# A change to a kernel

A Trainium2 kernel in Tile. Each change is traced through the code before it is run; then its result is given, and at the end why.

## The inputs

From the reference program:

~~~python
D_MODEL = 1024
BATCH = 1
SEQ = 512
DEPTH = 2
HEAD_DIM = 64
A_HEADS = 16
A_WIDTH = A_HEADS * HEAD_DIM
DILATED_PAIRS = ((128, 1), (512, 4), (2048, 16))
B_HEADS = D_MODEL // (2 * HEAD_DIM)
B_QK_WIDTH = 2 * B_HEADS * HEAD_DIM
B_V_DIM = 2 * HEAD_DIM
B_WIDTH = B_HEADS * B_V_DIM
IN_WIDTHS = (A_WIDTH, A_WIDTH, A_WIDTH, A_WIDTH,
             B_QK_WIDTH, B_QK_WIDTH, B_WIDTH, B_WIDTH,
             D_MODEL, D_MODEL)
IN_TOTAL = sum(IN_WIDTHS)
ROPE_THETA = 500000.0
ROPE_DIM = HEAD_DIM // 4
Q_BLOCK = 128
RMS_EPS = 1e-6
SUBLN_EPS = 1e-5
NEG = -1e30
kernel_name = 'hybrid_dilated_diff_gated_trunk'
_drawn_inputs = setup_inputs
def setup_inputs(seed: int = 0) -> dict:
    key = jax.random.key(seed)
    ks = jax.random.split(key, 16)
    f32 = jnp.float32
    x = jax.random.normal(ks[0], (BATCH, SEQ, D_MODEL), f32)
    norm_w = 1.0 + 0.02 * jax.random.normal(ks[1], (DEPTH, D_MODEL), f32)
    w_in = jax.random.normal(ks[2], (DEPTH, D_MODEL, IN_TOTAL), f32) * D_MODEL ** -0.5
    lambda_q1 = 0.1 * jax.random.normal(ks[3], (DEPTH, HEAD_DIM), f32)
    lambda_k1 = 0.1 * jax.random.normal(ks[4], (DEPTH, HEAD_DIM), f32)
    lambda_q2 = 0.1 * jax.random.normal(ks[5], (DEPTH, HEAD_DIM), f32)
    lambda_k2 = 0.1 * jax.random.normal(ks[6], (DEPTH, HEAD_DIM), f32)
    subln_w = 1.0 + 0.02 * jax.random.normal(ks[7], (DEPTH, B_V_DIM), f32)
    w_proj_a = jax.random.normal(ks[8], (DEPTH, A_WIDTH, D_MODEL), f32) * A_WIDTH ** -0.5
    w_proj_b = jax.random.normal(ks[9], (DEPTH, B_WIDTH, D_MODEL), f32) * B_WIDTH ** -0.5
    w_out = jax.random.normal(ks[10], (DEPTH, D_MODEL, D_MODEL), f32) * D_MODEL ** -0.5
    final_norm_w = 1.0 + 0.02 * jax.random.normal(ks[11], (D_MODEL,), f32)
    return {'x': x, 'norm_w': norm_w, 'w_in': w_in,
            'lambda_q1': lambda_q1, 'lambda_k1': lambda_k1,
            'lambda_q2': lambda_q2, 'lambda_k2': lambda_k2,
            'subln_w': subln_w, 'w_proj_a': w_proj_a, 'w_proj_b': w_proj_b,
            'w_out': w_out, 'final_norm_w': final_norm_w}
def setup_inputs(seed=0):
    import zlib
    import numpy as np
    out = dict(_drawn_inputs(seed))
    spreads = {}
    factors = {'norm_w': 3.663, 'subln_w': 8.0, 'final_norm_w': 2.828}
    for name, (base, spread) in spreads.items():
        noise = np.random.default_rng([zlib.crc32(name.encode()), seed]).standard_normal(out[name].shape)
        drawn = base * np.exp(spread * noise) if base else spread * noise
        out[name] = jnp.asarray(drawn.astype(out[name].dtype))
    for name, factor in factors.items():
        out[name] = (out[name] * factor).astype(out[name].dtype)
    return out
~~~

## The kernel

This version passes the check below. Parts that the changes do not touch are left out, as marked.

~~~python
import math
from contextlib import ExitStack
import numpy as np
import concourse.bass as bass
import concourse.tile as tile
from concourse import mybir
from concourse._compat import with_exitstack
F32 = mybir.dt.float32
F32R = mybir.dt.float32r
AF = mybir.ActivationFunctionType
OP = mybir.AluOpType
PSUM = bass.MemoryType.PSUM
DRAM = bass.MemoryType.DRAM
P = 128
T = 512
D = 1024
NB = 8
DEPTH = 2
HD = 64
SCALE = HD ** -0.5
BIG = 1e30
SWAP = [(i ^ 8) if i < 16 else i for i in range(32)]
def bits(ap):
    return ap.bitcast(F32)
@with_exitstack
def trunk_kernel(ctx: ExitStack, tc: tile.TileContext, x, xtok, ws, norm_w, subln_w, final_w, lams, negb, rope,
                 ident_in, out):
    nc = tc.nc
    fix = ctx.enter_context(tc.tile_pool(name="fix", bufs=1))
    blk = ctx.enter_context(tc.tile_pool(name="blk", bufs=32))
    wpool = ctx.enter_context(tc.tile_pool(name="wpool", bufs=3))
    att = ctx.enter_context(tc.tile_pool(name="att", bufs=2))
    tmp = ctx.enter_context(tc.tile_pool(name="tmp", bufs=10))
    small = ctx.enter_context(tc.tile_pool(name="small", bufs=4))
    psj = ctx.enter_context(tc.tile_pool(name="psj", bufs=3, space=PSUM))
    pss = ctx.enter_context(tc.tile_pool(name="pss", bufs=2, space=PSUM))
    pst = ctx.enter_context(tc.tile_pool(name="pst", bufs=2, space=PSUM))
    pso = ctx.enter_context(tc.tile_pool(name="pso", bufs=1, space=PSUM))
    dram = ctx.enter_context(tc.tile_pool(name="dram", bufs=1, space=DRAM))
    x1_dram = dram.tile([4, P, 2, T], F32, name="x1_dram")
    pa_dram = dram.tile([DEPTH, 4, P, D], F32, name="pa_dram")
    g_dram = dram.tile([DEPTH, 2, 4, P, D], F32, name="g_dram")
    v_dram = dram.tile([DEPTH, 2, 8, P, 4, P], F32, name="v_dram")
    yb_dram = dram.tile([DEPTH, 6, P, 2, T], F32, name="yb_dram")
    def b4(name):
        return blk.tile([P, 2, T], F32R, tag="b4", name=name)
    def f4(name):
        return blk.tile([P, 2, T], F32, tag="b4", name=name)
    def t2(name):
        return tmp.tile([P, T], F32, tag="t2", name=name)
    chunks, loads = plan()
    preps, need, first_prep, first_load = [], [], [], []
    n = 0
    for c, ch in enumerate(chunks):
        first_prep.append(len(preps))
        first_load.append(n)
        if ch[0] == "S":
            preps += [(c, i) for i in range(14)]
            need += [n + k for k in (3, 4, 4, 4, 5, 6, 6, 6)] + [n + 8] * 6
            n += 8
        else:
# ... lines 62 to 64 left out
            n += m
    raw, whi, wlo = {}, {}, {}
    n_load = [0]
    n_prep = [0]
    quarters = {}
    def load_to(i):
        while n_load[0] < min(i, len(loads)):
            j = n_load[0]
            if loads[j][0] == "add":
                n_load[0] += 1
                continue
            raw[j] = f4(f"raw{j}")
            to = raw[j].rearrange("p a t -> p (a t)")
            nc.sync.dma_start(to, ws[j])
            n_load[0] += 1
    def split(j, src):
        whi[j] = wpool.tile([P, 1024], F32R, tag="whi", name=f"whi{j}")
        wlo[j] = wpool.tile([P, 1024], F32R, tag="wlo", name=f"wlo{j}")
        nc.scalar.activation(whi[j], src, AF.Copy)
        nc.vector.tensor_tensor(wlo[j], src, bits(whi[j]), OP.subtract)
    def flat(t):
        return t.rearrange("p a t -> p (a t)")
    def sum_of(c, name, p, of, add):
        t = quarters[c, name, p] = f4(f"{name}_{c}{p}")
        nc.scalar.activation(flat(t), flat(of), AF.Copy, scale=-1.0)
        nc.gpsimd.dma_start(out=flat(t), in_=add, accum_op=OP.add)
    def stage_S(c, p):
        l0 = first_load[c]
        load_to(l0 + p + 1)
        quarters[c, "11", p] = raw.pop(l0 + p)
        sum_of(c, "T1", p, quarters[c, "11", p], ws[l0 + 6 + p])
    def prep_S(j, c, i):
        l0, q, p = first_load[c], quarters, i % 2
        if i < 2:
            q[c, "22", p] = raw.pop(l0 + 2 + p)
        elif i in (6, 7):
            q[c, "21", p] = raw.pop(l0 + 4 + p)
        name = ("11", "T1", "T2", "21", "T3", "22", "21")[i // 2]
        split(j, flat(q[c, name, p]))
        if i < 2:
            sum_of(c, "T3", p, q[c, "22", p], ws[l0 + 6 + p])
        elif i < 4:
            q[c, "T2", p] = f4(f"T2_{c}{p}")
            nc.vector.tensor_tensor(q[c, "T2", p], q[c, "T1", p], q[c, "22", p], OP.subtract)
        elif i in (8, 9):
            nc.vector.tensor_tensor(q[c, "21", p], q[c, "21", p], q[c, "T2", p], OP.add)
    def prep_to(i):
        while n_prep[0] <= min(i, len(preps) - 1):
            j = n_prep[0]
            c, k = preps[j]
# ... lines 115 to 117 left out
            else:
                split(j, flat(raw.pop(first_load[c] + k)))
            n_prep[0] += 1
            load_to(need[min(j + 3, len(need) - 1)])
            if j + 2 < len(preps):
                c, k = preps[j + 2]
                if chunks[c][0] == "S" and k < 2:
                    stage_S(c, k)
    chunk_no = [0]
    def next_chunk(what):
        c = chunk_no[0]
        chunk_no[0] += 1
        assert chunks[c][1] == what, (chunks[c], what)
        return c, first_prep[c]
    nw = fix.tile([P, DEPTH, NB], F32, name="nw")
    nc.sync.dma_start(nw, norm_w)
    ident = fix.tile([P, P], F32, name="ident")
    sw_in = fix.tile([P, DEPTH], F32, name="sw_in")
    nbt = fix.tile([P, 2, T], F32, name="nbt")
    ct = fix.tile([P, T], F32, name="ct")
    st = fix.tile([P, T], F32, name="st")
    rb = fix.tile([P, T], F32, name="rb")
    mhalf = fix.tile([P, 4], F32, name="mhalf")
    nc.vector.memset(mhalf, -0.5)
    pt0 = fix.tile([P, 2, 512], F32R, name="pt0")
    pt1 = fix.tile([P, 2, 640], F32R, name="pt1")
    pt2 = fix.tile([P, 2, 256], F32R, name="pt2")
    nc.gpsimd.memset(bits(pt1[:, :, 0:128]), 0.0)
    st_ = {"y": {}, "z": {}, "v": {}, "qk": {}}
    def h_block(layer, k, src):
        if k % 2 == 0 and (layer, k // 2) not in st_["hf"]:
            st_["hf"][layer, k // 2] = f4(f"hf{layer}{k // 2}")
        f = st_["hf"][layer, k // 2][:, k % 2]
        nc.scalar.activation(f, src, AF.Copy, scale=nw[:, layer, k:k + 1])
        h = b4(f"h{layer}_{k}")
        nc.vector.tensor_copy(h[:, 0], f)
        nc.vector.tensor_tensor(h[:, 1], f, bits(h[:, 0]), OP.subtract)
        st_["hnew"][k] = h
    LO, HI = slice(0, 256), slice(256, 512)
# ... lines 157 to 171 left out
    def h_split(layer, names):
        for name in names:
            for j in range(2):
                t = st_["sf"][name, j].rearrange("p k t -> p (k t)")
                s = b4(f"{name}_{layer}{j}")
                nc.scalar.activation(s[:, 0], t, AF.Copy)
                nc.vector.tensor_tensor(s[:, 1], t, bits(s[:, 0]), OP.subtract)
                st_["s"][name, j] = s
    def inv_sqrt(r, ps, scale, eps):
        nc.vector.tensor_scalar(r, ps[:, 0:4], scale, eps, OP.mult, OP.add)
        nc.gpsimd.tensor_tensor(r, r, mhalf, OP.pow)
    def square(layer, tb, c, src):
        if "ss" not in st_:
            st_["ss"] = small.tile([P, 2, 4], F32, tag="ssum", name=f"ss{layer}", bufs=2)
        ss = st_["ss"]
        scr = tmp.tile([P, T], F32, tag="t2", name=f"scr{layer}{tb}{c}")
        nc.scalar.activation(scr, src, AF.Square, accum_out=ss[:, c, tb:tb + 1])
    def rstd_cols():
        ss = st_.pop("ss")
        r = small.tile([P, 4], F32, tag="rstd", name="rstd", bufs=2)
        nc.vector.tensor_tensor(r, ss[:, 0], ss[:, 1], OP.add)
        inv_sqrt(r, r, 1.0 / D, 1e-6)
        st_["rcol"] = r
    def layer_tables():
        ps = pst.tile([P, T], F32, tag="t", name="ps_rb")
        for tb in range(4):
            nc.tensor.transpose(ps[:, tb * P:(tb + 1) * P], st_["rcol"][:, tb:tb + 1].to_broadcast([P, P]), ident)
        nc.scalar.activation(rb, ps, AF.Copy)
        nc.gpsimd.tensor_tensor(ct, rb, ct, OP.mult)
        nc.gpsimd.tensor_tensor(st, rb, st, OP.mult)
    def proj_T(what, rhs, evac, pool=None, tag="pj"):
        steps = []
        c, j0 = next_chunk(what)
        hold = {}
        def step(b, k):
            if b == 0 and k == 0:
                prep_to(j0 + 2)
            if k == 0:
                hold[b] = (pool or psj).tile([P, T], F32, tag=tag, name=f"pj{c}_{b}")
# ... lines 211 to 222 left out
        return steps
    def tok3(ps, hh, hl, wi, o, n, first, last):
        w_h, w_l = whi[wi][:, o:o + n], wlo[wi][:, o:o + n]
        nc.tensor.matmul(ps, hh, w_h, start=first, stop=False, skip_group_check=True)
        nc.tensor.matmul(ps, hh, w_l, start=False, stop=False, skip_group_check=True)
        nc.tensor.matmul(ps, hl, w_h, start=False, stop=last, skip_group_check=True)
    def proj_V(what, lhs, evac):
        steps = []
        c, j0 = next_chunk(what)
        hold = {}
        def step(tb, k):
            if tb == 0 and k == 0:
                prep_to(j0 + 2)
            if k == 0:
                hold[tb] = psj.tile([P, T], F32, tag="pj", name=f"pv{c}_{tb}")
            hb, t = lhs(k), slice(tb * P, tb * P + P)
            tok3(hold[tb][:, :256], hb[:, 0, t], hb[:, 1, t], j0 + k // 4, 256 * (k % 4), 256, k == 0, k == 7)
            if tb == 3 and k == 3:
                prep_to(j0 + 3)
            if k == 7:
                evac(tb, hold.pop(tb))
        for tb in range(4):
            for k in range(8):
                steps.append((360, lambda tb=tb, k=k: step(tb, k)))
        return steps
    ring = [0]
    def bank(name):
        ring[0] += 1
        pool, tag = (psj, "pj") if ring[0] % 5 < 3 else (pss, "s")
        return pool.tile([P, T], F32, tag=tag, name=name)
    def proj_W(what, lhs, evac):
        steps = []
        c, j0 = next_chunk(what)
        hold = {}
        def step(k, tb):
            if tb == 0 and k % 2 == 0:
                prep_to(j0 + k // 2 + 2)
            if k == 0:
                hold[tb] = bank(f"pw{c}_{tb}")
            hb, t = lhs(k), slice(tb * P, tb * P + P)
            tok3(hold[tb], hb[:, 0, t], hb[:, 1, t], j0 + k // 2, 512 * (k % 2), 512, k == 0, k == 7)
            if k == 7:
                evac(tb, hold.pop(tb))
# ... lines 266 to 269 left out
    def proj_S(what, evac, hook=None):
        steps = []
        c, j0 = next_chunk(what)
        X, Y, Z, cp = {}, {}, {}, {}
        def operand(i, kk, a):
            if i in (0, 3, 6):
                hb = st_["h"][kk + (0, 4)[i > 0]]
                o = 128 * a + (256 if i == 6 else 0)
            else:
                hb = st_["s"][{1: "S1", 2: "S2", 4: "S3", 5: "S4"}[i], kk // 2]
                o = 256 * (kk % 2) + 128 * a
            return hb[:, 0, o:o + P], hb[:, 1, o:o + P]
        def keep(name, ps, a):
            cp[name, a] = t2(f"{name}_{c}{a}")
            nc.scalar.activation(cp[name, a], ps, AF.Copy)
        def add(name, ps, a):
            t = cp.pop((name, a))
            nc.vector.tensor_tensor(t, ps, t, OP.add)
            return t
        def done(i, a):
            if i == 0:
                keep("c1", X[a], a)
            elif i == 1:
                keep("c5", Y[a], a)
            elif i == 2:
                keep("c2", X[a], a)
            elif i == 3:
                evac(a, 0, add("c1", Z.pop(a), a))
            elif i == 4:
                evac(2 + a, 1, add("c5", X[a], a))
            elif i == 5:
                evac(a, 1, add("c2", Y.pop(a), a))
            else:
                evac(2 + a, 0, X.pop(a))
        def step(i, kk, a):
            if a == 0 and kk % 2 == 0:
                prep_to(j0 + 2 * i + kk // 2 + 2)
            if kk == 0:
                if i == 0:
                    X[a] = pss.tile([P, T], F32, tag="s", name=f"X{c}_{a}")
                elif i == 1:
                    Y[a] = psj.tile([P, T], F32, tag="pj", name=f"Y{c}_{a}")
                elif i == 3:
                    Z[a] = pst.tile([P, T], F32, tag="t", name=f"Z{c}_{a}")
                if hook:
                    hook(i, a)
            ps = (X, Y, X, Z, X, Y, X)[i][a]
            hh, hl = operand(i, kk, a)
            tok3(ps, hh, hl, j0 + 2 * i + kk // 2, 512 * (kk % 2), 512, kk == 0 and i in (0, 1, 3),
                 kk == 3 and i in (3, 5, 6))
            if kk == 3:
                done(i, a)
        for i in range(7):
            for kk in range(4):
                for a in range(2):
                    steps.append((683, lambda i=i, kk=kk, a=a: step(i, kk, a)))
        return steps
    def hrhs(k):
        return st_["h"][k]
    def move(to, of):
        nc.sync.dma_start(bits(to), bits(of))
    def ev_qk(key):
        def f(b, ps):
            sw = t2(f"sw{key}{b}")
            nc.vector.stream_shuffle(sw, ps, SWAP)
            r = t2(f"rot{key}{b}")
            nc.vector.tensor_tensor(r, ps, ct, OP.mult)
            nc.gpsimd.tensor_tensor(sw, sw, st, OP.mult)
            nc.vector.tensor_tensor(r, r, sw, OP.add)
            hl = b4(f"hl{key}{b}")
            f_ = -SCALE if b == 0 else 1.0
            nc.scalar.activation(hl[:, 1], r, AF.Copy, scale=f_)
            nc.vector.scalar_tensor_tensor(hl[:, 0], r, f_, bits(hl[:, 1]), OP.mult, OP.subtract)
            if b == 0:
                qx = b4(f"qx{key}")
                for half in range(2):
                    mine = slice(64 * half, 64 * half + 64)
                    move(qx[0:64, half], hl[mine, 1])
                    move(qx[64:128, half], hl[mine, 0])
                st_["qk"][key] = [qx]
            else:
                for half in range(2):
                    kx = b4(f"kx{key}{half}")
                    mine = slice(64 * half, 64 * half + 64)
                    move(kx[0:64], hl[mine])
                    move(kx[64:128, 0], hl[mine, 1])
                    move(kx[64:128, 1], hl[mine, 0])
                    st_["qk"][key].append(kx)
        return f
    def ev_v(layer, br):
        def f(tb, half, src):
            v = t2(f"v{layer}{br}{tb}{half}") if (tb >= 2 and half == 0) else src
            nc.scalar.activation(v, src, AF.Copy, scale=st_["rcol"][:, tb:tb + 1])
            to = v_dram[layer, br, 4 * half:4 * half + 4, :, tb].rearrange("u p c -> p u c")
            nc.sync.dma_start(to, v.rearrange("p (u c) -> p u c", u=4))
        return f
    def load_v(key, store):
        store["vf"] = t2(f"vf{key}").rearrange("p (t c) -> p t c", t=4)
        nc.sync.dma_start(store["vf"], v_dram[key[0], key[1], key[2]])
    def split_v(key, store):
        n = 2 if key[1] == 0 else 1
        f = store["vf"].rearrange("p t (h d) -> p t h d", h=n)
        v = b4(f"vt{key}")
        vv = flat(v).rearrange("p (t h s d) -> p t h s d", t=4, h=n, s=2)
        nc.scalar.activation(vv[:, :, :, 0], f, AF.Copy)
        nc.vector.tensor_tensor(vv[:, :, :, 1], f, bits(vv[:, :, :, 0]), OP.subtract)
        store["v"] = flat(v).rearrange("p (t c) -> p t c", t=4)
    def ev_gate(layer, which):
        def f(tb, half, src):
            g = t2(f"g{layer}{which}{tb}{half}") if (tb >= 2 and half == 0) else src
            nc.scalar.activation(g, src, AF.Sigmoid, scale=st_["rcol"][:, tb:tb + 1])
            nc.sync.dma_start(g_dram[layer, which, tb, :, T * half:T * half + T], g)
        return f
    def ev_z(key):
        def f(b, ps):
            if b == 0:
                st_["z"][key] = att.tile([P, 2, T], F32, tag="z", name=f"z{key}")
            z = st_["z"][key]
            nc.vector.tensor_tensor(z[:, b], ps, rb, OP.mult)
            if b == 1:
                nc.scalar.activation(z, z, AF.Silu)
        return f
    def s_steps(key, half, br, store):
        qx, kx = st_["qk"][key][0], st_["qk"][key][1 + half]
        mn = small.tile([P, 4], F32, tag="mn", name=f"mn{key}{half}")
        den = small.tile([P, 4], F32, tag="den", name=f"den{key}{half}")
        pr = store["p", half] = []
        store["den", half] = den
        def s(i):
            n = (i + 1) * P
            ps = pss.tile([P, T], F32, tag="s", name=f"s{key}{half}{i}")
            q = qx[:, half, i * P:(i + 1) * P]
            if i == 1:
                p = att.tile([P, n], F32, tag="p1", bufs=3, name=f"p{key}{half}1")
            else:
                if i == 0:
                    store["pt", half] = f4(f"p{key}{half}").rearrange("p a t -> p (a t)")
                c = (896, 0, 512, 0)[i]
                p = store["pt", half][:, c:c + n]
            bias = nbt[:, br, 384 - 128 * i:512]
            if i == 0:
                nc.tensor.matmul(ps[:, :2 * P], q, kx[:, :, :P], start=True, stop=True)
                nc.vector.tensor_tensor(p, ps[:, :P], bias, OP.add)
                bias = p
                ps = ps[:, P:]
            else:
                nc.tensor.matmul(ps[:, :n], q, kx[:, 0, :n], start=True, stop=False)
                nc.tensor.matmul(ps[:, :n], q, kx[:, 1, :n], start=False, stop=True)
            nc.vector.tensor_tensor_reduce(p, ps[:, :n], bias, 1.0, 3e38, OP.add, OP.min, mn[:, i:i + 1])
            nc.scalar.activation(p, p, AF.Exp, bias=mn[:, i:i + 1], scale=-1.0, accum_out=den[:, i:i + 1])
            pr.append(p)
        return [(520, lambda i=i: s(i)) for i in range(4)]
    def t_steps(key, pr):
        def t(which):
            ps = pst.tile([P, T], F32, tag="t", name=f"t{key}{which}")
            if which == 0:
                todo = [(0, i, i * P) for i in range(4)]
                n, dst = 512, pt0[:, :, 0:512]
            elif which == 1:
                todo = [(3, 3, 0)] + [(1, i, i * P) for i in range(1, 4)]
                n, dst = 512, pt1[:, :, 128:640]
            else:
                todo = [(2, 2, 0), (2, 3, P)]
                n, dst = 256, pt2[:, :, 0:256]
            for j, i, c in todo:
                nc.tensor.transpose(ps[:, c:c + P], pr[i][:, j * P:(j + 1) * P], ident)
            nc.scalar.activation(dst[:, 0], ps[:, :n], AF.Copy)
            nc.vector.tensor_tensor(dst[:, 1], ps[:, :n], bits(dst[:, 0]), OP.subtract)
        return [(440, lambda w=w: t(w)) for w in range(3)]
    def pt_rhs(j, s):
        return [pt0[:, s, 0:512], pt1[:, s, 256:640], pt2[:, s, 0:256], pt1[:, s, 0:256]][j]
    def pt_block(j, i, s):
        t, c = ((pt0, i * P), (pt1, 256 + (i - 1) * P), (pt2, (i - 2) * P), (pt1, P))[j]
        return t[:, s, c:c + P]
    COL = [0, 128, 256, 256]
    def a_pair(layer, u):
        key = (layer, 0, u)
        store = {}
        def norm(half):
            r = small.tile([P, 4], F32, tag="r", name=f"r{key}{half}")
            nc.vector.reciprocal(r, store["den", half])
            for i in range(4):
                p = store["p", half][i]
                nc.scalar.activation(p, p, AF.Copy, scale=r[:, i:i + 1])
        def pv(half):
            o = pso.tile([P, T], F32, tag="o", name=f"o{key}{half}")
            for n, j in enumerate((0, 1, 3, 2)):
                v = store["v"][:, j, P * half:P * half + P]
                for s in range(2):
                    nc.tensor.matmul(o[:, COL[j]:], v, pt_rhs(j, s), start=(n == 0 and s == 0), stop=(n == 3 and s == 1))
            if half == 0:
                store["y"] = t2(f"y{key}")
                mine, other = slice(0, 64), slice(64, 128)
            else:
                mine, other = slice(64, 128), slice(0, 64)
            c = t2(f"c{key}{half}")
            nc.scalar.activation(c[mine], o[other], AF.Copy)
            nc.vector.tensor_tensor(store["y"][mine], o[mine], c[mine], OP.add)
        def fin():
            y = b4(f"ya{key}")
            st_["y"][layer, 0, u] = y
            f = store["y"]
            nc.vector.tensor_tensor(f, f, st_["z"][layer, 0, u // 2][:, u % 2], OP.mult)
            nc.scalar.activation(y[:, 0], f, AF.Copy)
            nc.vector.tensor_tensor(y[:, 1], f, bits(y[:, 0]), OP.subtract)
        def scores(half):
            ss = s_steps(key, half, 0, store)
            if half == 0:
                load_v(key, store)
            else:
                ss = [(0, lambda: split_v(key, store))] + ss
            w, f = ss[-1]
            ss[-1] = (w, lambda: (f(), norm(half)))
            return ss
        def values(half):
            vv = t_steps((key, half), store["p", half]) + [(1200, lambda: pv(half))]
            return vv + [(0, fin)] if half else vv
        return scores, values
    def b_head(layer, u):
        key = (layer, 1, u)
        store = {}
        def comb():
            r = small.tile([P, 4], F32, tag="rb0", name=f"rb{key}")
            q = small.tile([P, 4], F32, tag="rb1", name=f"rq{key}")
            nc.vector.reciprocal(q, store["den", 1])
            nc.vector.reciprocal(r, store["den", 0])
            nc.vector.scalar_tensor_tensor(q, q, nlam[:, layer:layer + 1], store["den", 0], OP.mult, OP.mult)
            store["r"] = r
            for i in range(4):
                p, p2 = store["p", 0][i], store["p", 1][i]
                nc.vector.scalar_tensor_tensor(p, p2, q[:, i:i + 1], p, OP.mult, OP.add)
        def pv(half):
            ps = pso.tile([P, T], F32, tag="o", name=f"o{key}{half}")
            for n in range(2):
                i = 2 * half + n
                for j in range(i + 1):
                    v = store["v"][:, j]
                    for s in range(2):
                        nc.tensor.matmul(ps[:, 256 * n:256 * n + 256], pt_block(j, i, s), v,
                                         start=(j == 0 and s == 0), stop=(j == i and s == 1))
            if half == 0:
                store["o"] = tmp.tile([P, 4, P], F32, tag="t2", name=f"of{key}")
                store["ss"] = small.tile([P, 4], F32, tag="rs", name=f"rs{key}")
            o = store["o"][:, 2 * half:2 * half + 2]
            pp = ps.rearrange("p (n s d) -> p n s d", n=2, s=2)
            nc.scalar.activation(o, pp[:, :, 0], AF.Copy)
            nc.vector.tensor_tensor(o, pp[:, :, 1], o, OP.add)
            for n in range(2):
                i = 2 * half + n
                r = store["r"][:, i:i + 1]
                scr = small.tile([P, P], F32, tag="sqs", name=f"sqs{key}{i}", bufs=2)
                nc.scalar.activation(scr, o[:, n], AF.Square, scale=r, accum_out=store["ss"][:, i:i + 1])
        def rms():
            r = store["ss"]
            inv_sqrt(r, r, 1.0 / P, 1e-5)
        def scale():
            r = store["ss"]
            nc.vector.tensor_tensor(r, r, store["r"], OP.mult)
            o = store["o"]
            nc.vector.tensor_tensor(o, o, r.unsqueeze(2).to_broadcast([P, 4, P]), OP.mult)
        def turn():
            ps = pst.tile([P, T], F32, tag="t", name=f"ot{key}")
            for tb in range(4):
                nc.tensor.transpose(ps[:, tb * P:(tb + 1) * P], store["o"][:, tb], ident)
            f = t2(f"yf{key}")
            z = st_["z"][layer, 1, u // 2][:, u % 2]
            nc.vector.scalar_tensor_tensor(f, ps, subw[:, layer:layer + 1], z, OP.mult, OP.mult)
            y = b4(f"yb{key}")
            st_["y"][layer, 1, u] = y
            nc.scalar.activation(y[:, 0], f, AF.Copy)
            nc.vector.tensor_tensor(y[:, 1], f, bits(y[:, 0]), OP.subtract)
            if u < 6:
                nc.sync.dma_start(yb_dram[layer, u], bits(y))
        def scores(half):
            ss = s_steps(key, half, 1, store)
            if half == 0:
                load_v(key, store)
            else:
                ss = [(0, lambda: split_v(key, store))] + ss
                w, f = ss[-1]
                ss[-1] = (w, lambda: (f(), comb()))
            return ss
        def values(half):
            if half == 0:
                return t_steps((key, 0), store["p", 0]) + [(900, lambda: pv(0)), (900, lambda: pv(1))]
            return [(0, rms), (0, scale), (0, lambda: None), (430, turn)]
        return scores, values
    def back(layer):
        for u in range(6):
            y = st_["y"][layer, 1, u] = b4(f"yr{layer}{u}")
            nc.sync.dma_start(bits(y), yb_dram[layer, u])
    def run(main, side=()):
        tot_m = sum(w for w, _ in main) or 1
        done, j = 0.0, 0
        n = len(side)
        for w, f in main:
            f()
            done += w
            while j < n and (j + 1) / (n + 1) <= done / tot_m:
                side[j][1]()
                j += 1
        while j < n:
            side[j][1]()
            j += 1
    def qk(layer, br, u):
        return lambda: proj_T((layer, "qk", br, u), hrhs, ev_qk((layer, br, u)))
    def zz(layer, br, s):
        return lambda: proj_T((layer, "z", br, s), hrhs, ev_z((layer, br, s)))
    def vs(layer, br):
        return lambda: proj_S((layer, "v", br), ev_v(layer, br))
    def gate(layer, which):
        return lambda: proj_S((layer, "gate", which), ev_gate(layer, which))
    pres = {}
    def pa(layer, i):
        c = slice(256 * i, 256 * i + 256)
        def pre():
            st_["pg", i] = f4(f"pg{layer}{i}").rearrange("p a (b c) -> p (a b) c", b=2)
            nc.sync.dma_start(st_["pg", i], g_dram[layer, 0, :, :, c].rearrange("t p c -> p t c"))
        def ev(tb, ps):
            t = st_["pg", i]
            nc.vector.tensor_tensor(t[:, tb], ps[:, :256], t[:, tb], OP.mult)
            if tb == 3:
                nc.sync.dma_start(pa_dram[layer, :, :, c].rearrange("t p c -> p t c"), t)
        pres[i] = pre
        return lambda: proj_V((layer, "pa", i), lambda k: st_["y"][layer, 0, k], ev)
    def turned(name, of):
        ps = pst.tile([P, T], F32, tag="t", name=name)
        for tb in range(4):
            nc.tensor.transpose(ps[:, tb * P:(tb + 1) * P], of(tb), ident)
        return ps
    def pb(layer, i):
        c = slice(T * i, T * i + T)
        m = {}
        def pre():
            for tb in range(4):
                m[tb] = f4(f"m{layer}{i}{tb}")
                nc.sync.dma_start(m[tb][:, 0], g_dram[layer, 1, tb, :, c])
                nc.sync.dma_start(m[tb][:, 1], pa_dram[layer, tb, :, c])
        def ev(tb, ps):
            g = m[tb]
            nc.vector.tensor_tensor(g[:, 0], ps, g[:, 0], OP.mult)
            nc.vector.tensor_tensor(g[:, 0], g[:, 0], g[:, 1], OP.add)
        def turn(j):
            k = 4 * i + j
            ps = turned(f"mt{layer}{k}", lambda tb: m[tb][:, 0, j * P:(j + 1) * P])
            mm = b4(f"mg{layer}{k}")
            st_["mg", k] = mm
            nc.scalar.activation(mm[:, 0], ps, AF.Copy)
            nc.vector.tensor_tensor(mm[:, 1], ps, bits(mm[:, 0]), OP.subtract)
        def turns():
            return [(300, lambda j=j: turn(j)) for j in range(4)]
        main = lambda: [(0, pre)] + proj_W((layer, "pb", i), lambda k: st_["y"][layer, 1, k], ev)
        return main, turns
    def outp(layer, i):
        c = slice(T * i, T * i + T)
        r = {}
        def pre():
            for tb in range(4):
                r[tb] = t2(f"xr{layer}{i}{tb}")
                nc.sync.dma_start(r[tb], xtok[tb, :, i])
        def ev(tb, ps):
            nc.vector.tensor_tensor(r[tb], ps, r[tb], OP.add)
            nc.sync.dma_start(x1_dram[tb, :, i], r[tb])
            square(layer + 1, tb, i, r[tb])
        def turn(j):
            h_block(layer + 1, 4 * i + j, turned(f"xt{layer}{i}{j}", lambda tb: r[tb][:, j * P:(j + 1) * P]))
        def turns():
            return [(300, lambda j=j: turn(j)) for j in range(4)]
        main = lambda: [(0, pre)] + proj_W((layer, "out", i), lambda k: st_["mg", k], ev)
        return main, turns
    xo = {}
    def final_out(layer, i):
        def pre():
            for tb in range(4):
                if i == 0:
                    xo[tb] = f4(f"xo{tb}")
                nc.sync.dma_start(xo[tb][:, i], x1_dram[tb, :, i])
        def ev(tb, ps):
            r = xo[tb][:, i]
            nc.vector.tensor_tensor(r, ps, r, OP.add)
            square(DEPTH, tb, i, r)
            if i == 1:
                ss = st_["ss"]
                rs = small.tile([P, 2], F32, tag="rf", name=f"rf{tb}")
                nc.vector.tensor_tensor(rs[:, 0:1], ss[:, 0, tb:tb + 1], ss[:, 1, tb:tb + 1], OP.add)
                nc.vector.tensor_scalar(rs[:, 0:1], rs[:, 0:1], 1.0 / D, 1e-6, OP.mult, OP.add)
                nc.gpsimd.tensor_tensor(rs[:, 1:2], rs[:, 0:1], mhalf[:, 0:1], OP.pow)
            nc.vector.tensor_tensor(r, r, fwb[:, i], OP.mult)
            if i == 1:
                nc.scalar.activation(xo[tb][:, 0], xo[tb][:, 0], AF.Copy, scale=rs[:, 1:2])
                nc.sync.dma_start(out[tb, :, 0], xo[tb][:, 0])
                nc.vector.tensor_scalar(xo[tb][:, 1], xo[tb][:, 1], rs[:, 1:2], None, OP.mult)
                nc.sync.dma_start(out[tb, :, 1], xo[tb][:, 1])
        return lambda: [(0, pre)] + proj_W((layer, "out", i), lambda k: st_["mg", k], ev)
    def chain(*parts):
        s = []
        for p in parts:
            s += p()
        return s
    st_["hnew"], st_["hf"], st_["sf"], st_["s"] = {}, {}, {}, {}
    for i in range(4):
        xt = f4(f"x0_{i}")
        st_["hf"][0, i] = xt
        if i == 0:
            for k in range(2):
                nc.sync.dma_start(xt[:, k], x[k])
                load_to(k + 1)
        else:
            nc.sync.dma_start(xt, x[2 * i:2 * i + 2].rearrange("m p t -> p m t"))
    xts = []
    for tb in range(4):
# ... lines 681 to 688 left out
    for tb in range(4):
# ... lines 690 to 692 left out
    nc.sync.dma_start(ct, rope[0])
    nc.sync.dma_start(st, rope[1])
    nc.sync.dma_start(nbt, negb)
    nc.sync.dma_start(sw_in, subln_w)
    nlam = fix.tile([P, DEPTH], F32, name="nlam")
    subw = fix.tile([P, DEPTH], F32, name="subw")
    def lambdas():
        lam_t = t2("lam_t")
        nc.sync.dma_start(lam_t, bass.AP(tensor=lams.tensor, offset=lams.offset, ap=[[0, P], [1, DEPTH * 4 * HD]]))
        lam_in = lam_t.rearrange("p (l i d) -> p l i d", l=DEPTH, i=4)
        e = small.tile([P, DEPTH, 2], F32, tag="lam", name="lam_e", bufs=1)
        scr = small.tile([P, HD], F32, tag="lams", name="lam_s", bufs=1)
        for layer in range(DEPTH):
# ... lines 706 to 709 left out
        for layer in range(DEPTH):
            init = 0.8 - 0.6 * math.exp(-0.3 * layer)
            nc.vector.tensor_tensor(nlam[:, layer:layer + 1], e[:, layer, 1:2], e[:, layer, 0:1], OP.subtract)
            nc.vector.tensor_scalar(nlam[:, layer:layer + 1], nlam[:, layer:layer + 1], -init, None, OP.add)
            nc.vector.tensor_scalar(subw[:, layer:layer + 1], sw_in[:, layer:layer + 1], 1.0 - init, None, OP.mult)
    for layer in range(DEPTH):
        st_["h"] = dict(st_["hnew"])
        st_["hnew"] = {}
        heads = [a_pair(layer, u) for u in range(8)] + [b_head(layer, u) for u in range(8)]
        late = []
        t = []
        for i, pool, tag in ((0, pss, "s"), (1, psj, "pj")):
            t += proj_T((layer, "z", 0, i), hrhs, lambda b, ps, e=ev_z((layer, 0, i)): late.append((e, b, ps)), pool, tag)
        def tables():
            rstd_cols()
            layer_tables()
            for e, b, ps in late:
                e(b, ps)
            late.clear()
        run(t[:25] + [(0, lambda: h_sums(layer, ("S1", "S2"))), (0, lambda: h_split(layer, ("S1", "S2"))), (0, tables)] + t[25:])
        for e, b, ps in late:
            e(b, ps)
        if layer == 0:
            lambdas()
        g = gate(layer, 0)()
        run(g[:4] + [(0, lambda: h_sums(layer, ("S3", "S4")))] + g[4:12] + [(0, lambda: h_split(layer, ("S3", "S4")))] + g[12:])
        run(vs(layer, 0)())
        run(gate(layer, 1)())
        run(qk(layer, 0, 0)())
        run(vs(layer, 1)())
        todo = {"qk": qk, "z": zz, "pa": pa}
        for w, names in enumerate(WINDOWS):
            side = []
            for half in range(2):
                here = heads[w][0](half)
                side += mix(here, heads[w - 1][1](half)) if w else here
            main = chain(*[todo[n[0]](layer, *n[1:]) for n in names])
            main = [(0, pres[n[1]]) for n in names if n[0] == "pa"] + main
            run(main + [(0, lambda: back(layer))] if w == 15 else main, side)
        last = layer + 1 == DEPTH
        b = [pb(layer, i) for i in range(2)]
        rest = heads[15][1](0) + heads[15][1](1) + [(0, lambda: None)] * 2
        if last:
            fwb = f4("fwb")
            nc.sync.dma_start(fwb, bass.AP(tensor=final_w.tensor, offset=final_w.offset, ap=[[0, P], [1, D]]))
            run(b[0][0](), rest)
            run(b[1][0](), b[0][1]())
            run(final_out(layer, 0)(), b[1][1]())
            run(final_out(layer, 1)())
        else:
            o = [outp(layer, i) for i in range(2)]
            run(b[0][0](), rest)
            run(b[1][0](), b[0][1]())
            run(b[1][1]())
            run(o[0][0]())
            nc.sync.dma_start(ct, rope[0])
            nc.sync.dma_start(st, rope[1])
            run(o[1][0](), o[0][1]())
            run(o[1][1]())
def mix(a, b):
    n, m = len(a), len(b)
    steps = [((i + 0.5) / n, 0, a[i]) for i in range(n)] + [((i + 0.6) / m, 1, b[i]) for i in range(m)]
    return [s[2] for s in sorted(steps, key=lambda s: s[:2])]
def windows():
    w = [[] for _ in range(16)]
    for u in range(1, 16):
        w[u - 1].append(("qk", u // 8, u % 8))
    for s, at in ((2, 3), (3, 5), (4, 7), (5, 11), (6, 13), (7, 15)):
        w[at].insert(0, ("z", s // 4, s % 4))
    for i, at in enumerate((9, 10, 12, 14)):
        w[at].append(("pa", i))
    return w
WINDOWS = windows()
def plan():
    chunks, loads = [], []
    r = np.arange
    for layer in range(DEPTH):
        order = [("z", 0, 0), ("z", 0, 1), ("gate", 0), ("v", 0), ("gate", 1), ("qk", 0, 0), ("v", 1)] + [n for w in WINDOWS for n in w]
        order += [(n, i) for n in ("pb", "out") for i in range(2)]
        for n in order:
            kind = {"gate": "S", "v": "S", "qk": "T", "z": "T", "pa": "V", "pb": "W", "out": "W"}[n[0]]
            chunks.append((kind, (layer, *n)))
            mat = n[0] if n[0] in ("pa", "pb", "out") else "in"
            if kind == "S":
                c = 8192 + 1024 * n[1] if n[0] == "gate" else 2048 + 4096 * n[1]
                f = [r(c, c + 512), r(c + 512, c + 1024)]
                for kh, p, fh in ((0, 0, 0), (0, 1, 0), (1, 0, 1), (1, 1, 1), (1, 0, 0), (1, 1, 0), (0, 0, 1), (0, 1, 1)):
                    loads.append((kind if kh >= fh else "add", mat, layer, 512 * kh + 256 * p, 256, f[fh]))
            elif kind == "W":
                for p in range(4):
                    loads.append((kind, mat, layer, 256 * p, 256, r(512 * n[1], 512 * n[1] + 512)))
            else:
                if n[0] == "qk":
                    q = 4096 * n[1] + 128 * n[2]
                    c = np.concatenate([r(q, q + 128), r(q + 1024, q + 1152)])
# ... lines 805 to 807 left out
                for p in range(2):
                    loads.append((kind, mat, layer, 512 * p, 512, c))
    return chunks, loads
def stream(mats):
    loads = plan()[1]
    o = np.empty((len(loads), P, 1024), np.float32)
    for i, (_, mat, layer, r0, n, c) in enumerate(loads):
        w = mats[mat][layer, r0:r0 + n, c[0]:c[0] + len(c)] if c[-1] - c[0] == len(c) - 1 else mats[mat][layer, r0:r0 + n][:, c]
        o[i].reshape(P, n // P, len(c))[:] = w.reshape(n // P, P, len(c)).transpose(1, 0, 2)
    return o
def tables():
    f = np.float32
    a = np.arange(0, 16, 2, dtype=f) / f(16)
    inv = f(1.0) / np.power(500000.0, a.astype(np.float64)).astype(f)
    ang = np.arange(T, dtype=f)[:, None] * inv[None, :].astype(f)
    c, s = np.cos(ang.astype(np.float64)).astype(f), np.sin(ang.astype(np.float64)).astype(f)
    rope = np.zeros((2, P, T), f)
    rope[0] = 1.0
    for h in (0, 64):
        for half in range(2):
# ... lines 828 to 838 left out
def kernel(x, norm_w, w_in, lambda_q1, lambda_k1, lambda_q2, lambda_k2, subln_w, w_proj_a, w_proj_b, w_out,
# ... lines 840 to 856 left out
    args = [nc.dram_tensor(f"{n}_d", a.shape, mybir.dt.from_np(a.dtype), kind="ExternalInput").ap()
            for n, a in arrays.items()]
    o = nc.dram_tensor("out_d", (4, P, 2, T), F32, kind="ExternalOutput").ap()
# ... lines 860 to 865 left out
~~~

## The check

Each version is built for the chip and then run in the instruction-level simulator with its race detector on. The run must end, and the outputs must be finite and agree with the reference within bounds. A version can fail by a data race, a semaphore race, a deadlock, NaN or inf, wrong values, a read of memory that it has not written, or a refusal by the build. The simulator fills memory that was never written with NaN and refuses most reads of bytes that still belong to an earlier tile. Tile gives a tile its slot at its first write; tiles of one tag take their slots in the order in which the code first writes them, while other ready work may be reordered; a deadlock over slots is found when the kernel is built.

## Change 1, to the kernel above

~~~diff
--- before.py
+++ after.py
@@ -19,6 +19,7 @@
 HD = 64
 SCALE = HD ** -0.5
 BIG = 1e30
+LAG = 6000
 SWAP = [(i ^ 8) if i < 16 else i for i in range(32)]
 def bits(ap):
     return ap.bitcast(F32)
@@ -27,7 +28,7 @@
                  ident_in, out):
     nc = tc.nc
     fix = ctx.enter_context(tc.tile_pool(name="fix", bufs=1))
-    blk = ctx.enter_context(tc.tile_pool(name="blk", bufs=32))
+    blk = ctx.enter_context(tc.tile_pool(name="blk", bufs=29))
     wpool = ctx.enter_context(tc.tile_pool(name="wpool", bufs=3))
     att = ctx.enter_context(tc.tile_pool(name="att", bufs=2))
     tmp = ctx.enter_context(tc.tile_pool(name="tmp", bufs=10))
@@ -73,8 +74,11 @@
             if loads[j][0] == "add":
                 n_load[0] += 1
                 continue
-            raw[j] = f4(f"raw{j}")
-            to = raw[j].rearrange("p a t -> p (a t)")
+            if loads[j][0] == "S":
+                t = f4(f"raw{j}")
+            else:
+                t = wpool.tile([P, 2, T], F32, tag="raw", name=f"raw{j}")
+            raw[j], to = t, flat(t)
             nc.sync.dma_start(to, ws[j])
             n_load[0] += 1
     def split(j, src):
@@ -327,7 +331,7 @@
     def hrhs(k):
         return st_["h"][k]
     def move(to, of):
-        nc.sync.dma_start(bits(to), bits(of))
+        nc.gpsimd.dma_start(bits(to), bits(of))
     def ev_qk(key):
         def f(b, ps):
             sw = t2(f"sw{key}{b}")
@@ -361,7 +365,7 @@
             v = t2(f"v{layer}{br}{tb}{half}") if (tb >= 2 and half == 0) else src
             nc.scalar.activation(v, src, AF.Copy, scale=st_["rcol"][:, tb:tb + 1])
             to = v_dram[layer, br, 4 * half:4 * half + 4, :, tb].rearrange("u p c -> p u c")
-            nc.sync.dma_start(to, v.rearrange("p (u c) -> p u c", u=4))
+            nc.scalar.dma_start(to, v.rearrange("p (u c) -> p u c", u=4))
         return f
     def load_v(key, store):
         store["vf"] = t2(f"vf{key}").rearrange("p (t c) -> p t c", t=4)
@@ -378,7 +382,7 @@
         def f(tb, half, src):
             g = t2(f"g{layer}{which}{tb}{half}") if (tb >= 2 and half == 0) else src
             nc.scalar.activation(g, src, AF.Sigmoid, scale=st_["rcol"][:, tb:tb + 1])
-            nc.sync.dma_start(g_dram[layer, which, tb, :, T * half:T * half + T], g)
+            nc.scalar.dma_start(g_dram[layer, which, tb, :, T * half:T * half + T], g)
         return f
     def ev_z(key):
         def f(b, ps):
@@ -390,12 +394,13 @@
                 nc.scalar.activation(z, z, AF.Silu)
         return f
     def s_steps(key, half, br, store):
-        qx, kx = st_["qk"][key][0], st_["qk"][key][1 + half]
-        mn = small.tile([P, 4], F32, tag="mn", name=f"mn{key}{half}")
-        den = small.tile([P, 4], F32, tag="den", name=f"den{key}{half}")
-        pr = store["p", half] = []
-        store["den", half] = den
         def s(i):
+            if i == 0:
+                store["mn", half] = small.tile([P, 4], F32, tag="mn", name=f"mn{key}{half}")
+                store["den", half] = small.tile([P, 4], F32, tag="den", name=f"den{key}{half}")
+                store["p", half] = []
+            qx, kx = st_["qk"][key][0], st_["qk"][key][1 + half]
+            mn, den, pr = store["mn", half], store["den", half], store["p", half]
             n = (i + 1) * P
             ps = pss.tile([P, T], F32, tag="s", name=f"s{key}{half}{i}")
             q = qx[:, half, i * P:(i + 1) * P]
@@ -419,8 +424,9 @@
             nc.scalar.activation(p, p, AF.Exp, bias=mn[:, i:i + 1], scale=-1.0, accum_out=den[:, i:i + 1])
             pr.append(p)
         return [(520, lambda i=i: s(i)) for i in range(4)]
-    def t_steps(key, pr):
+    def t_steps(key, store, half):
         def t(which):
+            pr = store["p", half]
             ps = pst.tile([P, T], F32, tag="t", name=f"t{key}{which}")
             if which == 0:
                 todo = [(0, i, i * P) for i in range(4)]
@@ -475,14 +481,14 @@
         def scores(half):
             ss = s_steps(key, half, 0, store)
             if half == 0:
-                load_v(key, store)
+                ss = [(0, lambda: load_v(key, store))] + ss
             else:
                 ss = [(0, lambda: split_v(key, store))] + ss
             w, f = ss[-1]
             ss[-1] = (w, lambda: (f(), norm(half)))
             return ss
         def values(half):
-            vv = t_steps((key, half), store["p", half]) + [(1200, lambda: pv(half))]
+            vv = t_steps((key, half), store, half) + [(1200, lambda: pv(half))]
             return vv + [(0, fin)] if half else vv
         return scores, values
     def b_head(layer, u):
@@ -539,11 +545,11 @@
             nc.scalar.activation(y[:, 0], f, AF.Copy)
             nc.vector.tensor_tensor(y[:, 1], f, bits(y[:, 0]), OP.subtract)
             if u < 6:
-                nc.sync.dma_start(yb_dram[layer, u], bits(y))
+                nc.gpsimd.dma_start(yb_dram[layer, u], bits(y))
         def scores(half):
             ss = s_steps(key, half, 1, store)
             if half == 0:
-                load_v(key, store)
+                ss = [(0, lambda: load_v(key, store))] + ss
             else:
                 ss = [(0, lambda: split_v(key, store))] + ss
                 w, f = ss[-1]
@@ -551,13 +557,23 @@
             return ss
         def values(half):
             if half == 0:
-                return t_steps((key, 0), store["p", 0]) + [(900, lambda: pv(0)), (900, lambda: pv(1))]
+                return t_steps((key, 0), store, 0) + [(900, lambda: pv(0)), (900, lambda: pv(1))]
             return [(0, rms), (0, scale), (0, lambda: None), (430, turn)]
         return scores, values
     def back(layer):
         for u in range(6):
             y = st_["y"][layer, 1, u] = b4(f"yr{layer}{u}")
             nc.sync.dma_start(bits(y), yb_dram[layer, u])
+    def merge(main, side):
+        done, j = 0.0, 0
+        for w, f in main:
+            f()
+            done += w
+            while j < len(side) and side[j][0] <= done:
+                side[j][1]()
+                j += 1
+        for _, f in side[j:]:
+            f()
     def run(main, side=()):
         tot_m = sum(w for w, _ in main) or 1
         done, j = 0.0, 0
@@ -579,18 +595,19 @@
         return lambda: proj_S((layer, "v", br), ev_v(layer, br))
     def gate(layer, which):
         return lambda: proj_S((layer, "gate", which), ev_gate(layer, which))
-    pres = {}
+    def pres_of(layer, i):
+        def pre():
+            c = slice(256 * i, 256 * i + 256)
+            st_["pg", i] = f4(f"pg{layer}{i}").rearrange("p a (b c) -> p (a b) c", b=2)
+            nc.sync.dma_start(st_["pg", i], g_dram[layer, 0, :, :, c].rearrange("t p c -> p t c"))
+        return pre
     def pa(layer, i):
         c = slice(256 * i, 256 * i + 256)
-        def pre():
-            st_["pg", i] = f4(f"pg{layer}{i}").rearrange("p a (b c) -> p (a b) c", b=2)
-            nc.sync.dma_start(st_["pg", i], g_dram[layer, 0, :, :, c].rearrange("t p c -> p t c"))
         def ev(tb, ps):
             t = st_["pg", i]
             nc.vector.tensor_tensor(t[:, tb], ps[:, :256], t[:, tb], OP.mult)
             if tb == 3:
-                nc.sync.dma_start(pa_dram[layer, :, :, c].rearrange("t p c -> p t c"), t)
-        pres[i] = pre
+                nc.gpsimd.dma_start(pa_dram[layer, :, :, c].rearrange("t p c -> p t c"), t)
         return lambda: proj_V((layer, "pa", i), lambda k: st_["y"][layer, 0, k], ev)
     def turned(name, of):
         ps = pst.tile([P, T], F32, tag="t", name=name)
@@ -629,7 +646,7 @@
                 nc.sync.dma_start(r[tb], xtok[tb, :, i])
         def ev(tb, ps):
             nc.vector.tensor_tensor(r[tb], ps, r[tb], OP.add)
-            nc.sync.dma_start(x1_dram[tb, :, i], r[tb])
+            nc.gpsimd.dma_start(x1_dram[tb, :, i], r[tb])
             square(layer + 1, tb, i, r[tb])
         def turn(j):
             h_block(layer + 1, 4 * i + j, turned(f"xt{layer}{i}{j}", lambda tb: r[tb][:, j * P:(j + 1) * P]))
@@ -738,27 +755,32 @@
         run(qk(layer, 0, 0)())
         run(vs(layer, 1)())
         todo = {"qk": qk, "z": zz, "pa": pa}
-        for w, names in enumerate(WINDOWS):
-            side = []
-            for half in range(2):
-                here = heads[w][0](half)
-                side += mix(here, heads[w - 1][1](half)) if w else here
-            main = chain(*[todo[n[0]](layer, *n[1:]) for n in names])
-            main = [(0, pres[n[1]]) for n in names if n[0] == "pa"] + main
-            run(main + [(0, lambda: back(layer))] if w == 15 else main, side)
+        main, side = [], []
+        for w in range(17):
+            names = WINDOWS[w] if w < 16 else []
+            here = [heads[w][0](half) if w < 16 else [] for half in range(2)]
+            there = [heads[w - 1][1](half) if w else [] for half in range(2)]
+            steps = mix(here[0], there[0]) + mix(here[1], there[1])
+            new = [(0, pres_of(layer, n[1])) for n in names if n[0] == "pa"]
+            new += chain(*[todo[n[0]](layer, *n[1:]) for n in names])
+            if w == 15:
+                new.append((0, lambda: back(layer)))
+            if w == 16:
+                b = [pb(layer, i) for i in range(2)]
+                new = b[0][0]()
+            start, length = sum(m[0] for m in main), sum(m[0] for m in new) * (0.7 if w == 16 else 1)
+            side += [(start + LAG * (w < 16 or 0.5) + length * (j + 1) / (len(steps) + 1), f) for j, (_, f) in enumerate(steps)]
+            main += new
+        merge(main, side)
         last = layer + 1 == DEPTH
-        b = [pb(layer, i) for i in range(2)]
-        rest = heads[15][1](0) + heads[15][1](1) + [(0, lambda: None)] * 2
         if last:
             fwb = f4("fwb")
             nc.sync.dma_start(fwb, bass.AP(tensor=final_w.tensor, offset=final_w.offset, ap=[[0, P], [1, D]]))
-            run(b[0][0](), rest)
             run(b[1][0](), b[0][1]())
             run(final_out(layer, 0)(), b[1][1]())
             run(final_out(layer, 1)())
         else:
             o = [outp(layer, i) for i in range(2)]
-            run(b[0][0](), rest)
             run(b[1][0](), b[0][1]())
             run(b[1][1]())
             run(o[0][0]())
@@ -775,7 +797,7 @@
     for u in range(1, 16):
         w[u - 1].append(("qk", u // 8, u % 8))
     for s, at in ((2, 3), (3, 5), (4, 7), (5, 11), (6, 13), (7, 15)):
-        w[at].insert(0, ("z", s // 4, s % 4))
+        w[at].append(("z", s // 4, s % 4))
     for i, at in enumerate((9, 10, 12, 14)):
         w[at].append(("pa", i))
     return w
~~~

### Trace

1. Hunks in order.
 - `LAG = 6000` is added.
 - `blk` goes from 32 to 29 slots.
 - Weight loads that are not "S" move to a new `wpool` tag `raw` with 3 slots.
 - `move` goes to the gpsimd queue. `v_dram` and `g_dram` stores go to scalar. `yb_dram`, `pa_dram` and `x1_dram` stores go to gpsimd.
 - `s_steps` and `t_steps` create or look up `mn`, `den`, `p` and `qk` inside the step. `load_v` becomes a step.
 - `merge` places side steps by absolute position.
 - `pres_of` replaces `pres`.
 - The 16 windows plus the first `pb` form one main list, with the side lagging it.
 - `z` is appended to its window instead of being put first.

2. Space. A `[P, 2, T]` F32 tile takes 2*512*4 = 4096 bytes per partition. `blk` gives up 3*4096 = 12288 and `raw` takes 3*4096 = 12288. The sum is unchanged.

3. `raw`. Is `flat` known when `load_to` uses it? It is a closure name, and `def flat` runs before the first call of `load_to`. Both consumers, `split(j, flat(raw.pop(...)))` and `quarters[...] = raw.pop`, still get a three-dimensional tile. The `need` values for T, V and W chunks are left out, so the exact lookahead against 3 slots cannot be formed.

4. Are 29 `b4` slots enough in the S phases, whose raws stay in `blk`?
 - Prep 0 and 1 exchange "11" for T3. By prep 3 the live set is T1_1, 22 x2, T3 x2, T2_0, 21 x2 and T2_1, which is 9.
 - During `vs(layer, 1)` that joins 8 `h`, 8 split sums (S1 to S4, two each) and 3 of head 0's `qx`/`kx`: 28.
 - For window 9, the count at T = 10928 is 8 `h`, 8 `ya`, 2 `pt`, 1 `vt`, 3 + 3 of `qk`, 1 `hl` and 1 `pg`: 27.
 Both fit. `h_sums` is only partly visible, so its phase is not settled exactly.

5. DMA engines. `move` copies F32 views on both sides, so gpsimd performs no cast. No moved DMA touches PSUM: `v` and `g` in the two evacuations are tiles that `add` returns or `t2` copies, except for `src` with `tb >= 2` and `half == 0`, where the `t2` copy is taken because `X.pop(a)` is PSUM. The stores are legal. The Trainium skill's DMA page says that the completion semaphore orders dependent DMAs, not the queue. Tile generates those waits from tile accesses, whichever engine issues.

6. Chunk order. `chain` and `b[0][0]()` call `next_chunk` in the order of `WINDOWS` and then `pb` 0. `plan` reads the same `WINDOWS`, so moving `z` moves its weights as well, and the assert holds.

7. `z` tag, 2 slots. A T chunk has 16 steps; taking 683 each (its cost line is left out) gives 10928. In window 3, z(0,2) first writes near 16392 after the window start. Head 1's `fin`, the last reader of the slot's old tile, belongs to window 2's side and lands before 6000 into window 3. For a late producer, take window 11: z(1,1) finishes at 21856, while head 10's `turn` sits at 6000 + 0.95*21856 = 26763. Window 15: z is done at 10928 and head 14's `turn` comes at 16382. Every read follows its write.

8. `y` producers. `pa` 0 starts at 10928 in window 9, after head 7's `fin` at about 5446. `back` runs at the end of window 15, after head 13's `turn`, which ends before 6000 in that window. With 683 per W step, head 15's `turn` is at 3000 + 0.9*15299 = 16769 into `pb` 0, ahead of the k = 7 step at 28*683 = 19124. Names and data are present in code order.

9. PSUM banks of `pb` 0. Which tags does `proj_W` hold? `bank` has `ring[0] += 1` and then `(psj, "pj") if ring[0] % 5 < 3 else (pss, "s")`. No other printed code calls it, so in layer 0 the four calls see 1, 2, 3 and 4: psj, psj, pss, pss. `pss` has `bufs=2`. Each tile is taken at `if k == 0: hold[tb] = bank(...)` and released only after `if k == 7: evac(tb, hold.pop(tb))`. From the fourth k = 0 step on, `pb` 0 owns both `pss` slots until its k = 7 steps.

10. What else needs `pss` in that span? In the old code `rest` was only head 15's values, which use `pst` and `pso`. Now window 15's side lags into `pb` 0. That window has 5 + 5 + 5 + 4 = 19 side steps, and its main is one `z`, length 10928. Relative to the start of `pb` 0, step j sits at 6000 - 10928 + 546.4*(j + 1).
 - Indices 0 to 9 are half 0, mixed with head 14's five value steps.
 - Half 1 is `split_v` 10, `rms` 11, s(0) 12, `scale` 13, s(1) 14, the empty step 15, s(2) 16, s(3) with `comb` 17, `turn` 18.
 - Positions: s(0) 2175, s(1) 3268, s(2) 4361, s(3) 4907.

11. Interleaving by hand. The `pb` main is `pre` at weight 0 and then the k = 0 steps at 683, 1366, 2049 and 2732. `merge` runs s(0) once `done >= 2175`, which is after the step that ends at 2732. By then tb 2 and tb 3 have first written their `pss` tiles. s(0) does `ps = pss.tile([P, T], F32, tag="s", ...)` and writes it as a third live tile in two slots.

12. Can the slot come free another way? The holder needs its k = 7 matmul, whose operand is `st_["y"][layer, 1, 7]`. That tile is written by head 15's `turn`, which needs `pv`. `pv` needs the transposes of `store["p", 0]` after `comb`, and `comb` reads `store["p", 1]` and `den` of half 1. Those come from s(0) to s(3) of half 1, which wait for the slot. The circle is closed by data.

13. Could reordering save it? First writes within tag `s` follow code order, so s(0) cannot take a slot ahead of pw tb 2 and tb 3. Nor can tb 2 or tb 3 finish without y 7.

14. Do the unseen costs matter? With T step cost c and W step cost w, s(3) is at 6000 - 1.6c, which must be under 4w to come before the last k = 0 step. At 683, the printed cost of the same 512-column `tok3` in `proj_S`, this is 4907 against 2732. Unprinted costs near that leave the order unchanged. The loop nest of `proj_W` is left out, but `step(k, tb)` and `prep_to` at `tb == 0` for each even k fit k on the outside.

15. Layer 1 starts with ring at 16 and takes 17 to 20, residues 2, 3, 4 and 0. Both `pss` slots are held there too.

16. Weighing. Space, operand legality, chunk order, `z`, `y` and the counted `b4` demand all hold. The fault is the overlap of head 15's last scores with the accumulators of `pb` 0 in the two `pss` slots. It is a data cycle on every schedule and is met while the kernel is built, before any value exists. The forecast is a deadlock over slots.

Verdict before the run: it deadlocks (chance of passing: 4 in 100).

### Result

The version deadlocked.

~~~text
DeadlockException: Deadlock detected!
Tile s(0, 1, 7)10_5984 (needed by I-5986, InstMatmult from kernel.py::416) is waiting for a slot of tag 's' of pool 'pss' (bufs=2); all of that tag's slots are held by pw32_2_5972, pw32_3_5978.
Tile pw33_1_6228 (needed by I-6229, InstMatmult from kernel.py::230) is waiting for a slot of tag 'pj' of pool 'psj' (bufs=3); all of that tag's slots are held by pw32_0_5940, pw32_1_5965, pw33_0_6224.
Tile whi118_6218 (needed by I-6220, InstActivation from kernel.py::87) is waiting for a slot of tag 'whi' of pool 'wpool' (bufs=3); all of that tag's slots are held by whi115_6046, whi116_6124, whi117_6158.
Tile raw97_6222 (needed by I-6223, InstDMACopy from kernel.py::82) is waiting for a slot of tag 'raw' of pool 'wpool' (bufs=3); all of that tag's slots are held by raw94_6050, raw95_6128, raw96_6162.
If the tiles on a line above must be live at the same time, raise bufs= for their tag or give some of them another tag.
  line 882, in kernel: with tile.TileContext(nc, schedule_with_timeline_sim=True) as tc:
~~~

## Trying a fix

Steps 9 to 12 found this fault: `pw32_2` and `pw32_3` fill `pss` (`bufs=2`), and `s(0, 1, 7)10` waits. The repair tried here leaves `pss` one slot in each layer; `psj` has an idle third bank there, which no side step uses.

~~~diff
--- before.py
+++ after.py
@@ -768,4 +768,5 @@
             if w == 16:
                 b = [pb(layer, i) for i in range(2)]
+                ring[0] = 4
                 new = b[0][0]()
             start, length = sum(m[0] for m in main), sum(m[0] for m in new) * (0.7 if w == 16 else 1)
~~~

Calls 5 to 8 leave residues 0, 1, 2 and 3: three `psj` banks and one `pss`. Head 15's scores can pass through the other slot, in both layers. The next chunks take 1, 2 and 2 `pss` banks, within both pools. The remaining risk is a hidden shortage among the 29 `b4` slots around the layer change or in layer 1; the counts seen make that unlikely. Chance of passing: 83 in 100.

The patched version passed the check.

The run bears out the cause and shows that no second shortage stood behind it; the patched version was not run on a chip. For the check, `ring[0] = 4` cures the fault. The whole lag stays, so head 15's scores still overlap `pb` 0. Given up are double buffering of those scores in `pss` and the old bank rotation of the later `proj_W` chunks.

## Why change 1 failed

A tile waits until a slot of its tag is free, and first writes within a tag keep code order; the statement of the check gives that order. A tile held until a later matmul must not fill a tag that the producer of that matmul's operand still needs.

`bank` gave the same two `pss` slots to `pb` 0 in the version before the change. What protected it was `rest`: only head 15's values ran beside `pb` 0, on `pst` and `pso`, and all score steps had ended with window 15.

On a chip. The build stops while the instructions are being ordered, so no program exists and nothing reaches a chip.

The trace in hindsight. The forecast was right. Steps 9 to 13 decided it, and they hold.

Step 8: "at about 5446" is 5454 (6000 + 0.95*10928 - 10928). Step 14: "must be under 4w" is false, because `merge` tests after each step; the bound is 3w, 2049 at 683, so "4907 against 2732" should read against 2049. Neither changes the finding.

The T cost of 683 in steps 7, 8, 10 and 14 and the W cost of 683 in steps 8, 11 and 14 are guesses, since those lines are left out; so is the loop nest of `proj_W`. The message confirms the resulting order for s(0).

The doubts of steps 3 and 4, three `raw` slots and 29 `b4` slots, are settled by the patched version, which keeps both counts.

To carry over. When side work is delayed past its window, check whether a delayed step needs a slot of a tag that the next phase's long-lived tiles already fill, and whether those tiles can be released without that step's result.
